# A change to a kernel

A Trainium2 kernel in raw Bass. Each change is traced through the code before it is run; then its result is given, and at the end why.

## The inputs

From the reference program:

~~~python
D_MODEL = 1024
BATCH = 1
SEQ = 256
DEPTH = 1
HEAD_DIM = 64
SWA_Q_HEADS = 8
SWA_KV_HEADS = 2
SWA_GROUP = SWA_Q_HEADS // SWA_KV_HEADS
WINDOW = 128
FOX_HEADS = 4
MLA_HEADS = 4
MLA_Q_RANK = 256
MLA_KV_RANK = 128
MLA_NOPE_DIM = 64
MLA_ROPE_DIM = 32
MLA_V_DIM = 64
ROPE_THETA = 10000.0
REL_BUCKETS = 32
REL_MAX_DIST = 128
D_FF = 2816
CONV_WIDTH = 3
Q_BLOCK = 128
EPS = 1e-6
NEG_INF = -1e30
SWA_WIDTH = SWA_Q_HEADS * HEAD_DIM
FOX_WIDTH = FOX_HEADS * HEAD_DIM
MLA_WIDTH = MLA_HEADS * MLA_V_DIM
MIX_WIDTH = SWA_WIDTH + FOX_WIDTH + MLA_WIDTH
SWA_COLS = (SWA_Q_HEADS + 2 * SWA_KV_HEADS) * HEAD_DIM
FOX_COLS = 3 * FOX_HEADS * HEAD_DIM + FOX_HEADS
MLA_COLS = MLA_Q_RANK + MLA_KV_RANK + MLA_ROPE_DIM
IN_COLS = SWA_COLS + FOX_COLS + MLA_COLS
MLA_QK_DIM = MLA_NOPE_DIM + MLA_ROPE_DIM
GLA_HEADS = 4
GLA_DK = 64
GLA_DV = 128
GLA_KEY_W = GLA_HEADS * GLA_DK
GLA_VAL_W = GLA_HEADS * GLA_DV
GLA_GATE_RANK = 16
GLA_GATE_NORMALIZER = 16.0
GLA_CHUNK = 64
def setup_inputs(seed=0):
    out = dict(first_inputs(seed))
    for name, value in second_inputs(seed + 1).items():
        if name != "x":
            out[name + "_2"] = value
    return out
def setup_inputs(seed=0):
    import zlib
    import numpy as np
    out = dict(_drawn_inputs(seed))
    spreads = {}
    factors = {'swa_sinks': 3.383,
     'b_alpha_2': 4.084,
     'gla_norm_g_2': 3.243,
     'pool_scale_2': 3.422,
     'b_router_group_2': 17.685,
     'b_router_expert_2': 27.131,
     'norm2_g_2': 2.881}
    for name, (base, spread) in spreads.items():
        noise = np.random.default_rng([zlib.crc32(name.encode()), seed]).standard_normal(out[name].shape)
        drawn = base * np.exp(spread * noise) if base else spread * noise
        out[name] = __import__('jax').numpy.asarray(drawn.astype(out[name].dtype))
    for name, factor in factors.items():
        out[name] = (out[name] * factor).astype(out[name].dtype)
    return out
~~~

## The kernel

This version passes the check below. Parts that the changes do not touch are left out, as marked.

~~~python
import math
from contextlib import ExitStack
import numpy as np
import concourse.bass as bass
from concourse import mybir
from concourse.alu_op_type import AluOpType as ALU
P = 128
S = 256
TT = S // P
D = 1024
KD = D // P
HD = 64
SWA_HEADS, SWA_KV, FOX_HEADS, MLA_HEADS = 8, 2, 4, 4
# ... lines 14 to 17 left out
MLA_QK = NOPE + ROPE
# ... lines 19 to 21 left out
FF_CHUNK = 256
# ... lines 23 to 37 left out
CH = 64
MORE = S // CH - 1
TASKS = SLOTS // CH
D_EXP = 256
NORM_PARTS = (2, 4, 2, 2, 2, 2, 2, 2, 2, 8, 2, 1, 1)
WHOLE = (2, 3, 4)
GROUP_SPANS = {2: slice(0, 512), 3: slice(512, 768), 4: slice(768, 1024)}
RING = 6
UNIT = 2048
TAIL = KV_RANK + ROPE + FOX_HEADS
FOX_K = HD + 33
SWA_ORDER = [0, 1, 4, 5, 2, 3, 6, 7]
U_PROJ = 0
U_WOUT = U_PROJ + 8
U_FFN = U_WOUT + 4
U_GLA = U_FFN + 3 * FF_CHUNKS
U_BRANCH = U_GLA + 16
U_WOUT2 = U_BRANCH + 4
# ... lines 56 to 59 left out
        self.at, self.size = {}, 0
    def add(self, name, n):
        self.at[name] = (self.size, self.size + n)
# ... lines 63 to 77 left out
RC = Columns()
# ... lines 79 to 93 left out
        self.engine, self.sem, self.n, self.extra = engine, sem, 0, 0
# ... lines 95 to 102 left out
def build(nc, x_in, units_in, const_in, vec_in, rows_in, small_in, bias_in, out):
# ... lines 104 to 106 left out
    MUL, ADD, SUB, MAX, MIN, EQ, GT = ALU.mult, ALU.add, ALU.subtract, ALU.max, ALU.min, ALU.is_equal, ALU.is_gt
    ds = bass.ds
    mm = nc.tensor.matmul
    ctx = ExitStack()
    with ctx:
        def sb(name, shape, dt=fp32):
# ... lines 113 to 118 stand in the diff
        with nc.sbuf_tensor("rows", [P, RC.size], fp32) as rows:
            pass
        third_low = sb("third_low", [P, UNIT], f32r)
# ... lines 122 to 125 left out
        with nc.sbuf_tensor("HN", [P, TT, D], fp32) as HN:
            pass
        third_high = sb("third_high", [P, UNIT], f32r)
        with nc.sbuf_tensor("HT", [P, KD, S], fp32) as HT:
            pass
        XW = sb("xw", [P, 2, KD, 2 * CH], f32r)
        junk = sb("junk", [P, D])
        RWH, RWL = (sb(f"rank_w_{part}", [P, KD * GLA_RANK], f32r) for part in ("high", "low"))
        ms = sb("ms", [P, len(NORM_PARTS), 8])
        rstd = sb("rstd", [P, len(NORM_PARTS), 8])
# ... lines 136 to 156 stand in the diff
            W = space.enter_context(nc.sbuf_tensor("token_onehot", [P, 2, S], f32r))
            EWH, EWL = parts_tensor("expert_w", (2, UNIT))
# ... lines 159 to 173 left out
        def v_(name, i):
            a = VC[name].start + i
            return vec[:, a:a + 1]
# ... lines 177 to 180 left out
        ident, ones, tri, stri, btri = c_("ident"), c_("ones"), c_("tri"), c_("stri"), c_("btri")
        causal, iota = c_("causal"), c_("iota")
        A = Arena()
# ... lines 184 to 189 left out
        VM = A.tile(TT, MLA_HEADS, HD)
# ... lines 191 to 195 left out
        fz, fabs, fexp, flog = (A.tile(TT, FOX_HEADS) for _ in range(4))
        NS = 3
        SM = A.tile(NS, P + S + 2)
# ... lines 199 to 206 stand in the diff
        AF = A.tile(2, 2, S)
        T2 = A.tile(TT, D)
        assert A.at <= FFN_FLOAT32
# ... lines 210 to 213 left out
        A = Arena(arena[:, 0:FFN_FLOAT32])
        AL = A.tile(S)
        at = A.at
# ... lines 217 to 222 left out
        at = A.at
        QZ = A.tile(2, TT, 2, P)
        T1a, T1b = (arena[:, at + n * 2 * S:at + (n + 1) * 2 * S].rearrange("p (a b) -> p a b", a=2) for n in range(2))
        at = A.at
        PB = A.tile(POOL_G, PAD + S)
        YP = arena[:, at:at + POOL_G * S].rearrange("p (a b) -> p a b", a=POOL_G)
        A = Arena(arena[:, parts_end + 2 * 4 * S + 4 * UNIT:ARENA])
        SP = A.space[:, 0:KD * S].rearrange("p (a b) -> p a b", a=KD)
        V, ST = A.tile(TT, GLA_VAL), A.tile(TT, GLA_HEADS, P)
        A = Arena(ht_space)
        RS = A.space[:, 0:4 * S].rearrange("p (a b) -> p a b", a=4)
        SS, KET = A.tile(3, 2, S), A.tile(TT, GLA_KEY)
        A = Arena(hn_space)
# ... lines 236 to 238 left out
        A = Arena(rows_space)
        UP = A.tile(POOL_G, PAD + S)
        YPH, YPL = (third_low[:, n * 4 * S:(n + 1) * 4 * S].rearrange("p (a b) -> p a b", a=4) for n in range(2))
        A = Arena(arena[:, parts_end:parts_end + 2 * 4 * S])
        PA = A.tile(POOL_G, PAD + S)
        OTH, OTL = (v.rearrange("p a b c -> p (a b) c") for v in (AFH[:, :, :, :], AFL[:, :, :, :]))
        A = Arena()
# ... lines 246 to 251 left out
        NJ = EXPERTS * MORE
# ... lines 253 to 259 left out
        TW = A.tile((MORE + 1) * 2 * EXPERTS)
# ... lines 261 to 264 left out
        x_loaded, const_loaded, vec_loaded, rows_loaded, small_loaded = map(
            sem, ("x_loaded", "const_loaded", "vec_loaded", "rows_loaded", "small_loaded"))
        ident_loaded = sem("ident_loaded")
        unit_loaded = [sem(f"unit_loaded{i}") for i in range(RING)]
        unit_used = sem("unit_used")
        squares_summed, eps_added, rstd_ready = map(sem, ("squares_summed", "eps_added", "rstd_ready"))
        hn_dve, hn_act, tr_done, ht_dve, ht_act = map(sem, ("hn_dve", "hn_act", "tr_done", "ht_dve", "ht_act"))
        x_ready, y_done, t2_ready = sem("x_ready"), sem("y_done"), sem("t2_ready")
        bias_loaded = sem("bias_loaded")
        evac_dve, evac_act = sem("evac_dve"), sem("evac_act")
        lat_hn, lat_tr, lat_ct, lat_up, q_split, qk_rot, qk_tr, qmt_sb, kmt_sb = map(
# ... lines 276 to 282 stand in the diff
        tap_last, gate_conv, gelu_done, act_ready = map(
            sem, ("tap_last", "gate_conv", "gelu_done", "act_ready"))
        al_done, al_sb, z_done, z_abs, z_log, la_ready, bc_done, exps_done = map(
            sem, ("al_done", "al_sb", "z_done", "z_abs", "z_log", "la_ready", "bc_done", "exps_done"))
        rank_hi, rank_lo, ot_hi, ot_lo, yp_hi, yp_lo = map(
            sem, ("rank_hi", "rank_lo", "ot_hi", "ot_lo", "yp_hi", "yp_lo"))
        g_dve, g_act, kend_tr, kend_sb, v_sb, st_done, st_sb, inc_done, states_ready, o_done, ohn_ready = map(
            sem, ("g_dve", "g_act", "kend_tr", "kend_sb", "v_sb", "st_done", "st_sb", "inc_done",
                  "states_ready", "o_done", "ohn_ready"))
        ot_tr, ot_sb, pool_in, pool_sums, pm_ready, pool_done, yp_sb, merged = map(
            sem, ("ot_tr", "ot_sb", "pool_in", "pool_sums", "pm_ready", "pool_done", "yp_sb", "merged"))
# ... lines 294 to 302 left out
        more_loaded, more_xw, more_up, more_silu, more_at, more_tr, more_ae, more_hi, more_lo, more_scattered = map(
            sem, ("more_loaded", "more_xw", "more_up", "more_silu", "more_at", "more_tr", "more_ae", "more_hi",
                  "more_lo", "more_scattered"))
        more_in, more_table, more_table_sb, more_added = map(
            sem, ("more_in", "more_table", "more_table_sb", "more_added"))
        out_ready, out_stored, final_x = sem("out_ready"), sem("out_stored"), sem("final_x")
        up_conv, pool_zero = sem("up_conv"), sem("pool_zero")
        dve_steps, act_steps, pool_steps = sem("dve_steps"), sem("act_steps"), sem("pool_steps")
        block = ctx.enter_context(nc.Block())
        def unit(engine, n, i=0):
            engine.wait_ge(unit_loaded[n % RING], 16 * (n // RING + 1) + 16 * i)
# ... lines 314 to 322 stand in the diff
            return U_EXP if e == 0 else U_EXP - 1 + 3 * e
# ... lines 324 to 329 stand in the diff
                return EWH[:, 1, :], EWL[:, 1, :]
# ... lines 331 to 336 stand in the diff
                e = (n - U_EXP) // 3
# ... lines 338 to 340 left out
        def split_hi(act, n, i=0):
            w = unit(act, n, i)
            if slot_free_at(n) is not None:
                act.wait_ge(unit_used, i * RING + slot_free_at(n))
            nc.scalar.activation(parts_slot(n)[0], w, ACT.Copy).then_inc(hi_ready, 1)
# ... lines 346 to 351 stand in the diff
        @block.sync
        def _(sp):
            sp.dma_start(X[:, :, :], x_in).then_inc(x_loaded, 16)
            sp.dma_start(ident, const_in[:, CC["ident"]]).then_inc(ident_loaded, 16)
# ... lines 356 to 390 left out
        def _(pe):
            busy_with = HT[:, :, :].rearrange("p a b -> p (a b)")
            def stay_busy(count, bank=0, data=busy_with):
                for _ in range(count):
                    mm(psum[:, bank, :], ident, data[:, 0:512], start=True, stop=True)
            def transposes(stage):
                done = stage + 1 + (2 if stage >= 2 else 0)
                pe.wait_ge(hn_dve, done)
                pe.wait_ge(hn_act, done)
                for b in range(KD // 2):
                    for k in range(2):
                        for tt in range(TT):
                            at = k * S + tt * P
                            last = nc.tensor.transpose(psum[:, b, at:at + P],
# ... lines 405 to 432 stand in the diff
                    if ready is not None:
                        pe.wait_ge(ready, max(j + 1, 2))
                    w = unit(pe, n0 + j)
                    for kk in range(2):
                        for tt in range(TT):
                            for n in range(2):
                                last = mm(psum[:, 4 + 2 * tt + n, :], lhs[:, 2 * j + kk, tt * P:(tt + 1) * P],
                                          w[:, kk * D + n * 512:kk * D + n * 512 + 512],
                                          start=j == 0 and kk == 0, stop=j == count - 1 and kk == 1)
                    last.then_inc(unit_used, 1)
            pe.wait_ge(ident_loaded, 16)
# ... lines 444 to 450 stand in the diff
                for qb in range(TT):
# ... lines 452 to 472 left out
            def values(s):
# ... lines 474 to 484 left out
                mm(o[:, 0:HD], PT[:, s % 2, 0, :], v[0], start=True, stop=True)
                mm(o[:, HD:P], PT[:, s % 2, 1, :], v[0], start=True, stop=False)
                mm(o[:, HD:P], PT[:, s % 2, 2, :], v[1], start=False, stop=True).then_inc(pv_done, 1)
# ... lines 488 to 508 stand in the diff
            logits(0)
            token_quarter(6, w, 1)
# ... lines 511 to 517 stand in the diff
            token_quarter(7, w, 1, TAIL)
# ... lines 519 to 523 left out
            turn(2)
# ... lines 525 to 531 stand in the diff
                last = feature_quarter(4, w, q)
# ... lines 533 to 541 left out
            mm(psum[:, 7, S:2 * S], FE[:, 0, :], const[:, CC["tri"].start:CC["ones"].stop], start=True, stop=False)
            mm(psum[:, 7, S + P:2 * S], FE[:, 1, :], tri, start=False, stop=True)
            for tt in range(TT):
# ... lines 545 to 551 stand in the diff
            token_quarter(5, w, 1)
# ... lines 553 to 561 left out
            mm(psum[:, 7, :], CKT[:, 0:P], s_("ukv"), start=True, stop=True).then_inc(lat_up, 1)
# ... lines 563 to 567 left out
            turn(5)
# ... lines 569 to 575 stand in the diff
            turn(6)
            feature_quarter(5, w, 1)
# ... lines 578 to 581 left out
            feature_quarter(5, w, 3).then_inc(unit_used, 1)
            pe.wait_ge(s_read, SWA_HEADS)
            pe.wait_ge(qk_rot, 1)
            for tt in range(TT):
                for h in range(MLA_HEADS):
# ... lines 587 to 593 stand in the diff
            pe.wait_ge(hn_dve, 2)
            pe.wait_ge(hn_act, 2)
            pe.wait_ge(pt_sb, SWA_HEADS)
# ... lines 597 to 600 left out
            logits(8)
# ... lines 602 to 610 stand in the diff
            pe.wait_ge(evac_act, 4)
# ... lines 612 to 622 left out
            out_quarter(0, w, 3).then_inc(unit_used, 1)
# ... lines 624 to 630 stand in the diff
            logits(14)
# ... lines 632 to 641 left out
            pe.wait_ge(hn_dve, 3)
            pe.wait_ge(hn_act, 3)
# ... lines 644 to 653 stand in the diff
            pe.wait_ge(hn_dve, 4)
# ... lines 655 to 676 stand in the diff
                    for half in range(2):
                        for k in range(KD):
                            if first and g == 0 and half == 0 and k % 2 == 0:
                                pe.wait_ge(ht_lo, k // 2 + 1)
# ... lines 681 to 700 left out
            with pe.Fori(0, (FF_CHUNKS - 3) // 2) as i:
                for c in (2, 3):
                    ffn_up(c + 1, U_FFN + 2 + 3 * c, i)
                    ffn_down(c, U_FFN + 4 + 3 * c, i, ready=i * 2 + (c + 1))
            ffn_down(FF_CHUNKS - 1, U_FFN + 3 * FF_CHUNKS - 1, ready=FF_CHUNKS, final=True)
            stay_busy(12, 2)
            transposes(3)
            pe.wait_ge(rank_lo, 1)
            for k in range(KD):
                if k % 2 == 0:
                    pe.wait_ge(ht_lo, KD // 2 + k // 2 + 1)
# ... lines 712 to 934 left out
        def _(act):
            step = Chain(act, act_steps)
            def mean_squares(event, parts, ready=None):
                assert len(parts) == NORM_PARTS[event]
                at = D
                for n, part in enumerate(parts):
# ... lines 941 to 947 left out
                    nc.scalar.activation(junk[:, at:at + size], part, ACT.Square, scale=size ** -0.5,
                                         accum_out=ms[:, event, n:n + 1]).then_inc(squares_summed, 1)
# ... lines 950 to 955 stand in the diff
                for b in (1, 3):
                    act.wait_ge(tr_done, 4 * (stage - (stage >= 2)) + b + 1)
                    for k in range(2):
                        last = nc.scalar.activation(HT[:, 2 * b + k, :], psum[:, b, k * S:(k + 1) * S], ACT.Copy,
                                                    scale=v_(gain, 2 * b + k))
# ... lines 961 to 970 stand in the diff
                                     bias=nmax[:, s, 0:1], accum_out=psums[:, s, 0:1])
# ... lines 972 to 978 left out
            def group_squares(event, groups):
                act.wait_ge(o_sb, groups)
# ... lines 981 to 1009 stand in the diff
# ... lines 1010 to 1019 left out
# ... lines 1020 to 1039 stand in the diff
            act.wait_ge(fox_pads, 1)
# ... lines 1041 to 1073 stand in the diff
                    split_hi(act, U_FFN + 2 + 3 * c, i)
                act.wait_ge(unit_used, i * 6 + (U_FFN + 1 + 3 * c if c else U_FFN + 2))
# ... lines 1076 to 1085 left out
                nc.scalar.activation(G[:, c % 2], U[:, c % 2, 0:2, :], ACT.Gelu_apprx_tanh).then_inc(gelu_done, 1)
# ... lines 1087 to 1094 left out
            split_hi(act, U_GLA)
# ... lines 1096 to 1102 stand in the diff
            split_hi(act, U_GLA + 2)
# ... lines 1104 to 1156 left out
            for m in (1, 3, 5, 7):
                act.wait_ge(xs_done, m + 1)
                nc.scalar.activation(XS[:, m, 0:SLOTS], psum[:, m % 4, :], ACT.Copy,
                                     scale=v_("norm2", m)).then_inc(xs_act, 1)
# ... lines 1161 to 1176 left out
            def high_results(par, weight):
                return nc.scalar.activation(YH[:, par, :], psum[:, 2:4, :].rearrange("p a b -> p (a b)"), ACT.Copy,
                                            scale=TW[:, ds(weight, 1)])
# ... lines 1180 to 1237 left out
        def _(pool):
# ... lines 1239 to 1292 left out
        def _(dve):
            step = Chain(dve, dve_steps)
            V_ = nc.vector
            tt_op, ts_op, stt = V_.tensor_tensor, V_.tensor_scalar, V_.scalar_tensor_tensor
# ... lines 1297 to 1307 left out
            def take_transposes(stage, gain):
                for b in (0, 2):
                    dve.wait_ge(tr_done, 4 * (stage - (stage >= 2)) + b + 1)
                    for k in range(2):
                        last = ts_op(HT[:, 2 * b + k, :], psum[:, b, k * S:(k + 1) * S], v_(gain, 2 * b + k), None, MUL)
                last.then_inc(ht_dve, 1)
            def add_branch(event, row):
                add_eps(event)
                for tt in range(TT):
                    roots_ready(event, tt + 1)
                    stt(T2[:, tt, :], psum[:, 4 + 2 * tt:6 + 2 * tt, :].rearrange("p a b -> p (a b)"),
# ... lines 1319 to 1324 stand in the diff
            V_.memset(QF[FOX_K - 1:FOX_K], -HD ** 0.5)
# ... lines 1326 to 1333 stand in the diff
                    dve.wait_ge(pt_done, s - NS + 1)
                ends = b[:, 0:P + S + 2:P + S + 1]
                if s < SWA_HEADS:
                    V_.tensor_copy(ends, r_("sinks")[:, s:s + 1].to_broadcast([P, 2]))
                else:
                    V_.memset(ends, NEG)
                dve.wait_ge(s_done, s + 1)
                scale = MLA_QK ** -0.5 if SWA_HEADS <= s < SWA_HEADS + MLA_HEADS else HD ** -0.5
                stt(b[:, 1:P + S + 1], psum[:, s % 2, 0:P + S], scale, bias[:, s, :] if s < SWA_HEADS else causal,
                    MUL, ADD).then_inc(s_read, 1)
                dve.wait_ge(s_read, s + 1)
                V_.tensor_reduce(nmax[:, s, 0:1], b[:, 0:P + 1], AX.X, MAX, negate=True)
                V_.tensor_reduce(nmax[:, s, 1:2], b[:, P + 1:P + S + 2], AX.X, MAX, negate=True).then_inc(mx_ready, 1)
# ... lines 1347 to 1353 left out
                last.then_inc(o_sb, 1)
# ... lines 1355 to 1375 stand in the diff
            for tt in range(TT):
                ts_op(CQ[:, tt, :], CQ[:, tt, :], rstd[:, 1, tt:tt + 1], None, MUL)
# ... lines 1378 to 1381 left out
            stt(FE[:, :, 0:P:32], fz, 0.0, flog, MIN, SUB).then_inc(flf_ready, 1)
            V_.tensor_copy(QR[:, :, MLA_HEADS, :], CK[:, :, P:P + ROPE])
            take_outputs(0)
            dve.wait_ge(unit_used, U_PROJ + 5)
            V_.tensor_copy(QA[:, 2:4, :], proj_bank(4)).then_inc(evac_dve, 1)
            dve.wait_ge(lat_tr, 1)
            for k in range(2):
                ts_op(CQT[:, k, :], psum[:, 6, k * S:(k + 1) * S], v_("q_lat", k), None, MUL)
            dve.wait_ge(lat_tr, 2)
# ... lines 1391 to 1396 stand in the diff
                last = V_.tensor_copy(KF[FOX_K - 1:FOX_K, f, :], FT[32 * f:32 * f + 1, :])
            last.then_inc(fk_sb, 1)
            def take_latents(tt):
# ... lines 1400 to 1402 left out
                return V_.tensor_copy(VM[:, tt], kv[:, :, NOPE:])
            take_latents(0)
# ... lines 1405 to 1410 stand in the diff
            lo, hi = QR[:, :, :, 0:HALF], QR[:, :, :, HALF:ROPE]
# ... lines 1412 to 1426 left out
            dve.wait_ge(unit_used, U_PROJ + 7)
# ... lines 1428 to 1467 stand in the diff
                    split_lo(dve, U_FFN + 2 + 3 * c, i)
# ... lines 1469 to 1496 left out
            tt_op(RWL[:, :], s_("a_low"), RWH[:, :].bitcast(fp32), SUB).then_inc(rank_lo, 1)
            split_lo(dve, U_GLA)
# ... lines 1499 to 1505 stand in the diff
            for t_ in (UP, PA, PB):
# ... lines 1507 to 1513 left out
            stt(zabs, z2, -1.0, z2, MUL, MAX).then_inc(z_abs, 1)
# ... lines 1515 to 1678 left out
            shape = [P, TASKS, NJ]
# ... lines 1680 to 1833 left out
def kernel(**inputs):
# ... lines 1835 to 1845 left out
    F = FOX_HEADS * HD
# ... lines 1847 to 1849 left out
    mixed = np.concatenate([*(np.arange(h * HD, (h + 1) * HD) for h in SWA_ORDER), np.arange(a_width + F, D),
# ... lines 1851 to 1857 left out
    q, k, v, r, low, pool, gg, gp = np.split(w, np.cumsum(widths)[:-1], axis=1)
# ... lines 1859 to 1898 left out
~~~

## The check

Each version is built for the chip and then run in the instruction-level simulator with its race detector on. The run must end, and the outputs must be finite and agree with the reference within bounds. A version can fail by a data race, a semaphore race, a deadlock, NaN or inf, wrong values, a read of memory that it has not written, or a refusal by the build. The simulator fills memory that was never written with NaN and refuses most reads of bytes that still belong to an earlier tile.

## Change 1, to the kernel above

~~~diff
--- before.py
+++ after.py
@@ -113,6 +113,8 @@
             return ctx.enter_context(nc.sbuf_tensor(name, shape, dt))
         def sem(name):
             return ctx.enter_context(nc.semaphore(name))
+        with nc.sbuf_tensor("ring_low", [P, RING, UNIT], f32r) as ring_low:
+            pass
         ring = sb("ring", [P, RING, UNIT])
         const = sb("const", [P, CC.size])
         vec = sb("vec", [P, VC.size])
@@ -136,21 +138,26 @@
         mse = ms
         neghalf = sb("neghalf", [P, 8])
         ARENA = 22528
-        FFN_FLOAT32, EXPERTS_FLOAT32 = 6144, 11776
+        FFN_FLOAT32, EXPERTS_FLOAT32, ATTENTION_FLOAT32 = 6144, 11776, ARENA - 2 * UNIT
         starti = sb("starti", [P, EXPERTS], i32)
         taski = sb("taski", [P, 5 * TASKS], i32)
         totali = sb("totali", [P, 1], i32)
         psum = ctx.enter_context(nc.psum_tensor("psum", [P, 8, 512], fp32))
         with nc.sbuf_tensor("arena", [P, ARENA], fp32) as arena:
             pass
+        def parts_of(space, name, shape):
+            return [space.enter_context(nc.sbuf_tensor(f"{name}_{part}", [P, *shape], f32r)) for part in ("high", "low")]
         with ExitStack() as space:
             def parts_tensor(name, shape):
-                return [space.enter_context(nc.sbuf_tensor(f"{name}_{part}", [P, *shape], f32r))
-                        for part in ("high", "low")]
+                return parts_of(space, name, shape)
             space.enter_context(nc.sbuf_tensor("ffn_float32", [P, FFN_FLOAT32], fp32))
             HTH, HTL = parts_tensor("ht", (KD, S))
             AFH, AFL = parts_tensor("af", (2, 2, S))
             FWH, FWL = parts_tensor("ffn_w", (2, UNIT))
+        with ExitStack() as space:
+            MIXH, MIXL = parts_of(space, "mixed", (KD, S))
+            space.enter_context(nc.sbuf_tensor("attention_float32", [P, ATTENTION_FLOAT32 - 2 * KD * S], fp32))
+            PWH = space.enter_context(nc.sbuf_tensor("proj_w_high", [P, 2, UNIT], f32r))
         with ExitStack() as space:
             space.enter_context(nc.sbuf_tensor("experts_float32", [P, EXPERTS_FLOAT32], fp32))
             YH = space.enter_context(nc.sbuf_tensor("weighted", [P, 2, D], f32r))
@@ -199,8 +206,9 @@
         PT = A.tile(2, 3, P)
         O = A.tile(TT, D)
         nmax, psums, rsum = A.tile(HEADS, 2), A.tile(HEADS, 2), A.tile(HEADS, 2)
-        assert A.at <= ARENA - KD * S
-        MIXT = arena[:, ARENA - KD * S:ARENA].rearrange("p (a b) -> p a b", a=KD)
+        assert A.at <= ATTENTION_FLOAT32 and SWA_HEADS * (P + S) + 4 * S >= 2 * KD * S
+        XTH = XW[:, :, :, :].rearrange("p a k n -> p (a k n)").rearrange("p (k n) -> p k n", k=KD)
+        XTL = third_high[:, :].rearrange("p (k n) -> p k n", k=KD)
         A = Arena()
         U = A.tile(2, 4, S)
         G = A.tile(2, 2, S)
@@ -276,7 +284,8 @@
             sem, ("lat_hn", "lat_tr", "lat_ct", "lat_up", "q_split", "qk_rot", "qk_tr", "qmt_sb", "kmt_sb"))
         fz_ready, flog_ready, flf_ready, ft_sb, fq_sb, fk_sb, fox_pads = map(
             sem, ("fz_ready", "flog_ready", "flf_ready", "ft_sb", "fq_sb", "fk_sb", "fox_pads"))
-        group_tr, gt_dve, gt_act = map(sem, ("group_tr", "gt_dve", "gt_act"))
+        group_tr, mix_hi, mix_lo = map(sem, ("group_tr", "mix_hi", "mix_lo"))
+        xt_hi, xt_lo = sem("xt_hi"), sem("xt_lo")
         s_done, s_read, mx_ready, exp_done, pt_done, pt_sb, pv_done, o_sb = map(
             sem, ("s_done", "s_read", "mx_ready", "exp_done", "pt_done", "pt_sb", "pv_done", "o_sb"))
         hi_ready, lo_ready, ht_hi, ht_lo, af_parts = map(sem, ("hi_ready", "lo_ready", "ht_hi", "ht_lo", "af_parts"))
@@ -314,9 +323,9 @@
             return ring[:, n % RING, :]
         def splits(n):
             if n < U_WOUT2:
-                return n - U_FFN + 1
+                return n + 1
             k = n - U_EXP
-            return U_WOUT2 - U_FFN + k + 1 - max(k - 1, 0) // 3
+            return U_WOUT2 + k + 1 - max(k - 1, 0) // 3
         def splits_per_turn(n):
             return RING if n < U_WOUT2 else 4
         def gate_of(e):
@@ -324,6 +333,8 @@
         def down_of(e):
             return UNITS - 1 if e == EXPERTS - 1 else U_EXP + 4 + 3 * e
         def parts_slot(n):
+            if n < U_FFN:
+                return PWH[:, n % 2, :], ring_low[:, n % RING, :]
             if n < U_WOUT2:
                 return FWH[:, n % 2, :], FWL[:, n % 2, :]
             if n != U_EXP and (n - U_EXP) % 3 != 2:
@@ -331,6 +342,8 @@
             e = (n - U_EXP + 1) // 3
             return (EWH[:, 0, :], EWL[:, 0, :]) if e % 2 == 0 else (third_high[:, :], third_low[:, :])
         def slot_free_at(n):
+            if n < U_FFN:
+                return n - 1 if n >= 2 else None
             if n < U_WOUT2:
                 return n - 1 if n >= U_FFN + 2 else None
             if n != U_EXP and (n - U_EXP) % 3 != 2:
@@ -346,6 +359,8 @@
         def split_lo(dve, n, i=0):
             dve.wait_ge(hi_ready, i * splits_per_turn(n) + splits(n))
             h, l = parts_slot(n)
+            if n == U_FFN + 1:
+                dve.wait_ge(unit_used, U_FFN - 1)
             nc.vector.tensor_tensor(l, ring[:, n % RING, :], h.bitcast(fp32), SUB).then_inc(lo_ready, 1)
         def proj_bank(i):
             return psum[:, i % 8, :].rearrange("p (a b) -> p a b", a=2)
@@ -405,28 +420,33 @@
                                                        HN[:, tt, (2 * b + k) * P:(2 * b + k + 1) * P], ident)
                     last.then_inc(tr_done, 1)
             def ht_ready(stage):
-                times = {0: 1, 4: 2}[stage]
-                pe.wait_ge(ht_dve, times)
-                pe.wait_ge(ht_act, times)
-            def feature_quarter(bank, w, q):
+                pe.wait_ge(ht_dve, 1)
+                pe.wait_ge(ht_act, 1)
+            def feature_quarter(bank, w, q, first=False):
                 half = q // 2
                 for k in range(4 * (q % 2), 4 * (q % 2) + 4):
-                    last = mm(psum[:, bank, half * S:half * S + S], w[:, k * FF_CHUNK + half * P:k * FF_CHUNK + half * P + P],
-                              HT[:, k, :], start=k == 0, stop=k == KD - 1)
+                    if first and q < 2 and k % 2 == 0:
+                        pe.wait_ge(xt_lo, k // 2 + 1)
+                    a = k * FF_CHUNK + half * P
+                    last = by_parts(psum[:, bank, half * S:half * S + S], [v[:, a:a + P] for v in w],
+                                    (XTH[:, k, :], XTL[:, k, :]), k == 0, k == KD - 1)
                 return last
             def token_quarter(bank, w, q, n=256):
                 tt = q // 2
                 for k in range(4 * (q % 2), 4 * (q % 2) + 4):
-                    last = mm(psum[:, bank, tt * S:tt * S + n], HT[:, k, tt * P:(tt + 1) * P],
-                              w[:, k * FF_CHUNK:k * FF_CHUNK + n], start=k == 0, stop=k == KD - 1)
+                    a = k * FF_CHUNK
+                    last = by_parts(psum[:, bank, tt * S:tt * S + n], [v[:, k, tt * P:(tt + 1) * P] for v in (XTH, XTL)],
+                                    [v[:, a:a + n] for v in w], k == 0, k == KD - 1)
                 return last
             def key_value_unit(bank, w):
                 for q in range(2):
-                    feature_quarter(bank, w, q)
+                    feature_quarter(bank, w, q, first=True)
                 for tt in range(TT):
                     for k in range(KD):
-                        last = mm(psum[:, bank, S + tt * P:S + (tt + 1) * P], HT[:, k, tt * P:(tt + 1) * P],
-                                  w[:, k * FF_CHUNK + P:k * FF_CHUNK + 2 * P], start=k == 0, stop=k == KD - 1)
+                        a = k * FF_CHUNK + P
+                        last = by_parts(psum[:, bank, S + tt * P:S + (tt + 1) * P],
+                                        [v[:, k, tt * P:(tt + 1) * P] for v in (XTH, XTL)],
+                                        [v[:, a:a + P] for v in w], k == 0, k == KD - 1)
                 return last
             def rows_out(n0, count, lhs, ready=None):
                 for j in range(count):
@@ -444,7 +464,14 @@
             pe.wait_ge(x_loaded, 16)
             stay_busy(3, 4, X[:, 0, :])
             transposes(0)
-            ht_ready(0)
+            def parts(n, i=0):
+                pe.wait_ge(lo_ready, i * splits_per_turn(n) + splits(n))
+                return parts_slot(n)
+            def by_parts(o, l, r, start, stop):
+                pairs = ((0, 0), (0, 1), (1, 0))[0:2 * len(l) - 1]
+                for a, b in pairs:
+                    last = mm(o, l[a], r[b], start=start and (a, b) == pairs[0], stop=stop and (a, b) == pairs[-1])
+                return last
             def logits(s):
                 if s >= 2:
                     pe.wait_ge(s_read, s - 1)
@@ -488,21 +515,22 @@
             def group_transposes(k, bank, half=0):
                 for tt in range(TT):
                     at = half * S + tt * P
-                    last = nc.tensor.transpose(psum[:, bank, at:at + P], HN[:, tt, k * P:(k + 1) * P], ident)
+                    last = nc.tensor.transpose(psum[:, bank, at:at + P], O[:, tt, k * P:(k + 1) * P], ident)
                 last.then_inc(group_tr, 1)
             def out_quarter(j, w, q):
                 kk, tt = q // 2, 1 - q % 2
                 for n in range(2):
-                    last = mm(psum[:, 4 + 2 * tt + n, :], MIXT[:, 2 * j + kk, tt * P:(tt + 1) * P],
-                              w[:, kk * D + n * 512:kk * D + n * 512 + 512],
-                              start=j == 0 and kk == 0, stop=j == 3 and kk == 1)
+                    a = kk * D + n * 512
+                    last = by_parts(psum[:, 4 + 2 * tt + n, :],
+                                    [v[:, 2 * j + kk, tt * P:(tt + 1) * P] for v in (MIXH, MIXL)],
+                                    [v[:, a:a + 512] for v in w], j == 0 and kk == 0, j == 3 and kk == 1)
                 return last
-            key_value_unit(4, unit(pe, U_PROJ)).then_inc(unit_used, 1)
-            w = unit(pe, U_PROJ + 1)
+            key_value_unit(4, parts(U_PROJ)).then_inc(unit_used, 1)
+            w = parts(U_PROJ + 1)
             for q in range(4):
                 last = feature_quarter(5, w, q)
             last.then_inc(unit_used, 1)
-            w = unit(pe, U_PROJ + 2)
+            w = parts(U_PROJ + 2)
             token_quarter(6, w, 0)
             pe.wait_ge(evac_act, 1)
             pe.wait_ge(evac_dve, 1)
@@ -511,7 +539,7 @@
             logits(1)
             token_quarter(6, w, 2)
             token_quarter(6, w, 3).then_inc(unit_used, 1)
-            w = unit(pe, U_PROJ + 3)
+            w = parts(U_PROJ + 3)
             token_quarter(7, w, 0, TAIL)
             turn(0)
             logits(2)
@@ -525,7 +553,7 @@
             token_quarter(7, w, 3, TAIL).then_inc(unit_used, 1)
             values(2)
             turn(3)
-            w = unit(pe, U_PROJ + 4)
+            w = parts(U_PROJ + 4)
             feature_quarter(4, w, 0)
             values(3)
             for q in range(1, 4):
@@ -545,7 +573,7 @@
                 last = nc.tensor.transpose(psum[:, 7, tt * P:(tt + 1) * P], CK[:, tt, 0:P], ident)
             last.then_inc(lat_tr, 1)
             uq = s_("uq").rearrange("p (k n) -> p k n", k=2)
-            w = unit(pe, U_PROJ + 5)
+            w = parts(U_PROJ + 5)
             token_quarter(5, w, 0)
             pe.wait_ge(evac_dve, 3)
             logits(4)
@@ -569,7 +597,7 @@
             logits(7)
             pe.wait_ge(q_split, 1)
             mm(psum[:, 4, :], CKT[:, P:S], s_("ukv"), start=True, stop=True).then_inc(lat_up, 1)
-            w = unit(pe, U_PROJ + 6)
+            w = parts(U_PROJ + 6)
             pe.wait_ge(evac_act, 3)
             feature_quarter(5, w, 0)
             values(5)
@@ -587,7 +615,7 @@
                     nc.tensor.transpose(psum[0:MLA_QK, tt, h * P:(h + 1) * P], QM[:, tt, h, :], ident)
                     last = nc.tensor.transpose(psum[0:MLA_QK, 6 + tt, h * P:(h + 1) * P], KM[:, tt, h, :], ident)
             last.then_inc(qk_tr, 1)
-            w = unit(pe, U_PROJ + 7)
+            w = parts(U_PROJ + 7)
             pe.wait_ge(evac_dve, 4)
             feature_quarter(5, w, 0)
             feature_quarter(5, w, 1)
@@ -602,9 +630,8 @@
             feature_quarter(5, w, 2)
             logits(9)
             feature_quarter(5, w, 3).then_inc(unit_used, 1)
-            pe.wait_ge(gt_dve, 1)
-            pe.wait_ge(gt_act, 1)
-            w = unit(pe, U_WOUT)
+            pe.wait_ge(mix_lo, 4)
+            w = parts(U_WOUT)
             out_quarter(0, w, 0)
             turn(8)
             logits(10)
@@ -624,7 +651,7 @@
             values(10)
             turn(11)
             logits(13)
-            w = unit(pe, U_WOUT + 1)
+            w = parts(U_WOUT + 1)
             out_quarter(1, w, 0)
             values(11)
             turn(12)
@@ -644,10 +671,9 @@
             pe.wait_ge(s_read, HEADS)
             for k in range(2):
                 group_transposes(4 + k, k)
-            w = unit(pe, U_WOUT + 2)
+            w = parts(U_WOUT + 2)
             values(15)
-            pe.wait_ge(gt_dve, 2)
-            pe.wait_ge(gt_act, 2)
+            pe.wait_ge(mix_lo, 6)
             for q in range(4):
                 last = out_quarter(2, w, q)
             last.then_inc(unit_used, 1)
@@ -655,22 +681,13 @@
             pe.wait_ge(hn_act, 4)
             for k in range(2):
                 group_transposes(6 + k, k)
-            w = unit(pe, U_WOUT + 3)
-            pe.wait_ge(gt_dve, 3)
-            pe.wait_ge(gt_act, 3)
+            w = parts(U_WOUT + 3)
+            pe.wait_ge(mix_lo, 8)
             for q in range(4):
                 last = out_quarter(3, w, q)
             last.then_inc(unit_used, 1)
             stay_busy(12)
             transposes(2)
-            def parts(n, i=0):
-                pe.wait_ge(lo_ready, i * splits_per_turn(n) + splits(n))
-                return parts_slot(n)
-            def by_parts(o, l, r, start, stop):
-                pairs = ((0, 0), (0, 1), (1, 0))[0:2 * len(l) - 1]
-                for a, b in pairs:
-                    last = mm(o, l[a], r[b], start=start and (a, b) == pairs[0], stop=stop and (a, b) == pairs[-1])
-                return last
             def ffn_up(c, n0, i=0, first=False):
                 for g in range(2):
                     w = parts(n0 + g, i)
@@ -950,6 +967,8 @@
                     at += size
             def norm(event, stage, ready=None):
                 mean_squares(event, [X[:, tt, :] for tt in range(TT)], ready)
+                if event == 0:
+                    split_hi(act, U_PROJ)
                 act.wait_ge(rstd_ready, roots_before(event) + 2)
                 nc.scalar.activation(HN[:, 1, :], X[:, 1, :], ACT.Copy, scale=rstd[:, event, 1:2]).then_inc(hn_act, 1)
             def take_transposes(stage, gain):
@@ -961,10 +980,18 @@
                 last.then_inc(ht_act, 1)
             def copy(out_, in_):
                 return nc.scalar.activation(out_, in_, ACT.Copy)
+            def high_tokens(stage, gain, dst, done):
+                for b in range(KD // 2):
+                    act.wait_ge(tr_done, 4 * (stage - (stage >= 2)) + b + 1)
+                    for k in range(2):
+                        last = nc.scalar.activation(dst[:, 2 * b + k, :], psum[:, b, k * S:(k + 1) * S], ACT.Copy,
+                                                    scale=v_(gain, 2 * b + k))
+                    last.then_inc(done, 1)
             act.wait_ge(x_loaded, 16)
             norm(0, 0)
             act.wait_ge(vec_loaded, 16)
-            take_transposes(0, "attn_pre")
+            high_tokens(0, "attn_pre", XTH, xt_hi)
+            split_hi(act, U_PROJ + 1)
             def exps(s):
                 act.wait_ge(mx_ready, s + 1)
                 nc.scalar.activation(SM[:, s % NS, 0:P + 1], SM[:, s % NS, 0:P + 1], ACT.Exp,
@@ -981,29 +1008,35 @@
                 mean_squares(event, [O[:, tt, GROUP_SPANS[event]] for tt in range(TT)])
             def group_scale(event):
                 act.wait_ge(rstd_ready, roots_before(event + 1))
-                nc.scalar.activation(HN[:, 1, GROUP_SPANS[event]], O[:, 1, GROUP_SPANS[event]], ACT.Copy,
-                                     scale=rstd[:, event, 1:2]).then_inc(hn_act, 1)
-            def group_gain(k, bank, half):
-                return nc.scalar.activation(MIXT[:, k, :], psum[:, bank, half * S:(half + 1) * S], ACT.Copy,
-                                            scale=v_("group", k))
+                o = O[:, 1, GROUP_SPANS[event]]
+                nc.scalar.activation(o, o, ACT.Copy, scale=rstd[:, event, 1:2]).then_inc(hn_act, 1)
+            def group_high(k, bank, half=0):
+                act.wait_ge(group_tr, k + 1 + (k + 1) % 2 * (k < 4))
+                nc.scalar.activation(MIXH[:, k, :], psum[:, bank, half * S:(half + 1) * S], ACT.Copy,
+                                     scale=v_("group", k)).then_inc(mix_hi, 1)
             act.wait_ge(unit_used, U_PROJ + 1)
             copy(KA, psum[:, 4, 0:S])
             copy(VA, psum[:, 4, S:2 * S].rearrange("p (a b) -> p a b", a=TT)).then_inc(evac_act, 1)
+            split_hi(act, U_PROJ + 2)
+            split_hi(act, U_PROJ + 3)
             exps(0)
             exps(1)
             act.wait_ge(unit_used, U_PROJ + 3)
+            split_hi(act, U_PROJ + 4)
             copy(CQ, proj_bank(6)).then_inc(evac_act, 1)
             take_probs(0)
             exps(2)
             take_probs(1)
             exps(3)
             take_probs(2)
+            split_hi(act, U_PROJ + 5)
             take_probs(3)
             act.wait_ge(evac_dve, 2)
             mean_squares(1, [*(proj_bank(6)[:, tt, :] for tt in range(TT)), *(CK[:, tt, 0:P] for tt in range(TT))])
             act.wait_ge(fz_ready, 1)
             step(nc.scalar.activation(fexp, fabs, ACT.Exp, scale=-1.0))
             nc.scalar.activation(flog, fexp, ACT.Ln, bias=1.0).then_inc(flog_ready, 1)
+            split_hi(act, U_PROJ + 6)
             act.wait_ge(ft_sb, 1)
             act.wait_ge(fox_pads, 1)
             for f in range(FOX_HEADS):
@@ -1020,20 +1053,21 @@
             exps(6)
             act.wait_ge(unit_used, U_PROJ + 6)
             copy(VF, proj_bank(5)).then_inc(evac_act, 1)
+            split_hi(act, U_PROJ + 7)
             take_probs(5)
             exps(7)
             take_probs(6)
             take_probs(7)
             group_squares(2, 2)
+            split_hi(act, U_WOUT)
             act.wait_ge(qk_tr, 1)
             for tt in range(TT):
                 last = copy(KMT[0:MLA_QK, :, tt * P:(tt + 1) * P],
                             psum[0:MLA_QK, 6 + tt, :].rearrange("p (h n) -> p h n", h=MLA_HEADS))
             last.then_inc(kmt_sb, 1)
             group_scale(2)
-            act.wait_ge(group_tr, 4)
-            group_gain(2, 2, 0)
-            group_gain(3, 2, 1).then_inc(gt_act, 1)
+            for k in range(4):
+                group_high(k, (4, 2)[k // 2], k % 2)
             exps(8)
             exps(9)
             act.wait_ge(unit_used, U_PROJ + 8)
@@ -1041,33 +1075,30 @@
             for odd in range(2):
                 last = copy(KF[0:HD, odd::2, :], proj_bank(5)[HD * odd:HD * odd + HD])
             last.then_inc(evac_act, 1)
+            split_hi(act, U_WOUT + 1)
             for s in range(8, HEADS):
                 take_probs(s)
                 if s == 12:
                     group_squares(3, 3)
                 if s + 2 < HEADS:
                     exps(s + 2)
+                if s == 10:
+                    split_hi(act, U_WOUT + 2)
                 if s == 13:
                     group_scale(3)
-            act.wait_ge(group_tr, 6)
-            group_gain(5, 1, 0).then_inc(gt_act, 1)
+            for k in range(2):
+                group_high(4 + k, k)
+            split_hi(act, U_WOUT + 3)
             group_squares(4, 4)
             group_scale(4)
-            act.wait_ge(group_tr, 8)
-            group_gain(7, 1, 0).then_inc(gt_act, 1)
+            for k in range(2):
+                group_high(6 + k, k)
             for n in range(2):
                 split_hi(act, U_FFN + n)
             act.wait_ge(unit_used, U_FFN)
             mean_squares(5, [psum[:, 4 + 2 * tt:6 + 2 * tt, :].rearrange("p a b -> p (a b)") for tt in range(TT)])
-            def high_tokens(stage, gain):
-                for b in range(KD // 2):
-                    act.wait_ge(tr_done, 4 * (stage - (stage >= 2)) + b + 1)
-                    for k in range(2):
-                        last = nc.scalar.activation(HTH[:, 2 * b + k, :], psum[:, b, k * S:(k + 1) * S], ACT.Copy,
-                                                    scale=v_(gain, 2 * b + k))
-                    last.then_inc(ht_hi, 1)
             norm(6, 2, 1)
-            high_tokens(2, "ffn_pre")
+            high_tokens(2, "ffn_pre", HTH, ht_hi)
             c0, cb = VC["conv"].start, VC["conv_b"].start
             def ffn(c, i=0):
                 if c < FF_CHUNKS - 1:
@@ -1096,7 +1127,7 @@
             act.wait_ge(unit_used, U_GLA)
             mean_squares(7, [psum[:, 4 + 2 * tt:6 + 2 * tt, :].rearrange("p a b -> p (a b)") for tt in range(TT)])
             norm(8, 3, 3)
-            high_tokens(3, "norm1")
+            high_tokens(3, "norm1", HTH, ht_hi)
             split_hi(act, U_GLA + 1)
             act.wait_ge(al_done, 1)
             copy(AL[0:GLA_RANK, :], psum[0:GLA_RANK, 4, 0:S]).then_inc(al_sb, 1)
@@ -1319,6 +1350,13 @@
                         rstd[:, event, tt:tt + 1], r_(row), MUL, MUL).then_inc(t2_ready, 1)
                     dve.wait_ge(t2_ready, 2 * (event == 7) + tt + 1)
                     tt_op(X[:, tt, :], X[:, tt, :], T2[:, tt, :], ADD).then_inc(x_ready, 1)
+            def low_tokens(done, gain, dst, high, hi_sem, lo_sem):
+                for b in range(KD // 2):
+                    dve.wait_ge(hi_sem, done + b + 1)
+                    for k in (2 * b, 2 * b + 1):
+                        last = stt(dst[:, k, :], psum[:, b, (k % 2) * S:(k % 2 + 1) * S], v_(gain, k),
+                                   high[:, k, :].bitcast(fp32), MUL, SUB)
+                    last.then_inc(lo_sem, 1)
             V_.memset(QF[HD:FOX_K], 0.0)
             V_.memset(KF[HD:FOX_K], 0.0)
             step(V_.memset(FE, 0.0))
@@ -1326,8 +1364,12 @@
             V_.memset(KF[HD:HD + 1], HD ** 0.5).then_inc(fox_pads, 1)
             dve.wait_ge(x_loaded, 16)
             norm(0)
+            split_lo(dve, U_PROJ)
             dve.wait_ge(vec_loaded, 16)
-            take_transposes(0, "attn_pre")
+            dve.wait_ge(tr_done, 4)
+            low_tokens(0, "attn_pre", XTL, XTH, xt_hi, xt_lo)
+            split_lo(dve, U_PROJ + 1)
+            split_lo(dve, U_PROJ + 2)
             def maxima(s):
                 b = SM[:, s % NS, :]
                 if s >= NS:
@@ -1355,21 +1397,28 @@
             def group_scale(event):
                 add_eps(event)
                 roots_ready(event)
-                ts_op(HN[:, 0, GROUP_SPANS[event]], O[:, 0, GROUP_SPANS[event]], rstd[:, event, 0:1], None, MUL
-                      ).then_inc(hn_dve, 1)
-            def group_gain(k, bank, half):
-                return ts_op(MIXT[:, k, :], psum[:, bank, half * S:(half + 1) * S], v_("group", k), None, MUL)
+                o = O[:, 0, GROUP_SPANS[event]]
+                ts_op(o, o, rstd[:, event, 0:1], None, MUL).then_inc(hn_dve, 1)
+            def group_low(k, bank, half=0):
+                dve.wait_ge(mix_hi, k + 1 + (k + 1) % 2 * (k < 4))
+                stt(MIXL[:, k, :], psum[:, bank, half * S:(half + 1) * S], v_("group", k),
+                    MIXH[:, k, :].bitcast(fp32), MUL, SUB).then_inc(mix_lo, 1)
             dve.wait_ge(unit_used, U_PROJ + 2)
             V_.tensor_copy(QA[:, 0:2, :], proj_bank(5)).then_inc(evac_dve, 1)
             dve.wait_ge(rows_loaded, 16)
             dve.wait_ge(bias_loaded, 16)
-            for s in range(4):
-                maxima(s)
+            split_lo(dve, U_PROJ + 3)
+            maxima(0)
+            maxima(1)
+            split_lo(dve, U_PROJ + 4)
+            maxima(2)
+            maxima(3)
             dve.wait_ge(unit_used, U_PROJ + 4)
             V_.tensor_copy(CK, proj_bank(7)[:, :, 0:TAIL]).then_inc(evac_dve, 1)
             dve.wait_ge(evac_dve, 2)
             step(tt_op(fz, CK[:, :, P + ROPE:TAIL], r_("forget").unsqueeze(1).to_broadcast([P, TT, FOX_HEADS]), ADD))
             stt(fabs, fz, -1.0, fz, MUL, MAX).then_inc(fz_ready, 1)
+            split_lo(dve, U_PROJ + 5)
             add_eps(1)
             roots_ready(1)
             dve.wait_ge(evac_act, 2)
@@ -1391,6 +1440,7 @@
             ts_op(CKT, psum[:, 7, 0:S], v_("kv_lat", 0), None, MUL).then_inc(lat_ct, 1)
             V_.tensor_copy(FT, psum[:, 7, S:2 * S]).then_inc(ft_sb, 1)
             maxima(4)
+            split_lo(dve, U_PROJ + 6)
             maxima(5)
             dve.wait_ge(ft_sb, 1)
             for f in range(FOX_HEADS):
@@ -1405,6 +1455,7 @@
             maxima(6)
             maxima(7)
             step(take_latents(1))
+            split_lo(dve, U_PROJ + 7)
             dve.wait_ge(const_loaded, 16)
             dve.wait_ge(q_split, 2)
             nh = MLA_HEADS + 1
@@ -1428,40 +1479,39 @@
             for odd in range(2):
                 last = V_.tensor_copy(QF[0:HD, odd::2, :], proj_bank(5)[HD * odd:HD * odd + HD])
             last.then_inc(evac_dve, 1)
+            split_lo(dve, U_WOUT)
             dve.wait_ge(qk_tr, 1)
             for tt in range(TT):
                 last = V_.tensor_copy(QMT[0:MLA_QK, :, tt * P:(tt + 1) * P],
                                       psum[0:MLA_QK, tt, :].rearrange("p (h n) -> p h n", h=MLA_HEADS))
             last.then_inc(qmt_sb, 1)
             group_scale(2)
-            dve.wait_ge(group_tr, 2)
-            group_gain(0, 4, 0)
-            group_gain(1, 4, 1).then_inc(gt_dve, 1)
-            for s in range(8, 14):
+            for k in range(4):
+                group_low(k, (4, 2)[k // 2], k % 2)
+            maxima(8)
+            maxima(9)
+            split_lo(dve, U_WOUT + 1)
+            for s in range(10, 13):
                 maxima(s)
+            split_lo(dve, U_WOUT + 2)
+            maxima(13)
             take_outputs(2)
             maxima(14)
             group_scale(3)
             maxima(15)
-            dve.wait_ge(group_tr, 5)
-            group_gain(4, 0, 0).then_inc(gt_dve, 1)
+            for k in range(2):
+                group_low(4 + k, k)
             take_outputs(3)
             group_scale(4)
-            dve.wait_ge(group_tr, 7)
-            group_gain(6, 0, 0).then_inc(gt_dve, 1)
+            split_lo(dve, U_WOUT + 3)
+            for k in range(2):
+                group_low(6 + k, k)
             for n in range(2):
                 split_lo(dve, U_FFN + n)
             add_branch(5, "attn_post")
             dve.wait_ge(x_ready, 2)
             norm(6)
-            def low_tokens(done, gain):
-                for b in range(KD // 2):
-                    dve.wait_ge(ht_hi, done + b + 1)
-                    for k in (2 * b, 2 * b + 1):
-                        last = stt(HTL[:, k, :], psum[:, b, (k % 2) * S:(k % 2 + 1) * S], v_(gain, k),
-                                   HTH[:, k, :].bitcast(fp32), MUL, SUB)
-                    last.then_inc(ht_lo, 1)
-            low_tokens(0, "ffn_pre")
+            low_tokens(0, "ffn_pre", HTL, HTH, ht_hi, ht_lo)
             c0 = VC["conv"].start
             def ffn(c, i=0):
                 if c < FF_CHUNKS - 1:
@@ -1499,7 +1549,7 @@
             add_branch(7, "ffn_post")
             dve.wait_ge(x_ready, 4)
             norm(8)
-            low_tokens(KD // 2, "norm1")
+            low_tokens(KD // 2, "norm1", HTL, HTH, ht_hi, ht_lo)
             split_lo(dve, U_GLA + 1)
             V_.memset(QZ, 0.0)
             V_.memset(ST, 0.0)
~~~

### Trace

1. The diff, in order.
- `ring_low` (f32r) is allocated and released just before `ring`, so both share bytes.
- `ATTENTION_FLOAT32` = 22528 − 4096 = 18432. `MIXH`, `MIXL` and `PWH` overlay the arena.
- `XTH` is a view of `XW`, and `XTL` a view of `third_high`.
- `gt_*` is replaced by `mix_hi`/`mix_lo`; `xt_hi`/`xt_lo` are new.
- `splits`, `parts_slot`, `slot_free_at` and `split_lo` now cover units 0 to 11.
- PE: projection and output matmuls become `by_parts`; group transposes read `O`; `ht_ready` waits for 1.
- ACT and DVE: `high_tokens`/`low_tokens` now serve stage 0 too, new `group_high`/`group_low`, in-place `group_scale`, and inserted splits.

2. Arena map, in floats.
- Attention: `MIXH` 0–2048, `MIXL` 2048–4096, filler 4096–18432, `PWH` slot 0 18432–20480, slot 1 20480–22528.
- FFN: floats 0–6144, `HTH`/`HTL` to 10240, `AFH`/`AFL` to 12288, `FWH` 12288–16384, `FWL` slot 0 16384–18432, slot 1 18432–20480.
- `FWL` slot 1, written for unit 13, falls on `PWH` slot 0, last read by unit 10. Can DVE overwrite it early? `split_lo` has `if n == U_FFN + 1: dve.wait_ge(unit_used, U_FFN - 1)`, which is 11, and unit 10's release is the 11th. This closes.

3. Does `FWH`, or `FWL` slot 0, overwrite live `O`, `PT` or `SM`? ACT reaches `split_hi(act, U_FFN + n)` only after `group_high(7, 1)`, which waits `group_tr` 8. By then PE has finished every transpose out of `O`, and `values(15)` before that. DVE follows through `hi_ready`.

4. `MIXH`/`MIXL` cover 0–4096. The assertion `SWA_HEADS * (P + S) + 4 * S >= 2 * KD * S` reads 3072 + 1024 = 4096, matching bias and `QA` as the first tiles; their declarations are left out. The first write follows `group_tr` 2. That follows `hn_dve` 2, after `maxima(7)` and `logits(7)`, the last uses of bias and `QA`. The bound `A.at <= ATTENTION_FLOAT32` rests on left-out tile lines, so its total cannot be formed.

5. `XTL` is `third_high`, allocated after `HN` was released, so it sits on `HN` (2048 floats each). Could DVE write it while PE still transposes `HN`? `dve.wait_ge(tr_done, 4)` precedes `low_tokens`. Later scaled groups no longer use `HN`; they stay in `O`. The next `HN` write is `norm(6)`, behind `unit_used` 12. Closed.

6. `XTH` is `XW`, 2·8·128 = 2048 floats, on the bytes of the released `HT`. `stay_busy(12)` reads `HT` although stage 0 no longer writes it by that name. The bytes hold `XTH`, written by ACT and ordered before PE by `xt_lo`, so they are not NaN. `ht_dve`/`ht_act` now count only stage 4, which agrees with the wait for 1.

7. Token parts. For b = 0..3 ACT waits `tr_done` b+1, writes two `XTH` rows and raises `xt_hi`. DVE waits `xt_hi` b+1 before reading the same bank, so the two never meet in it. PE's first quarter waits `xt_lo` 1 and 2, its second 3 and 4. All four banks are therefore free before the logits reuse banks 0 and 1.

8. In-place low weights. `split_lo` writes `ring_low[:, n % RING, :]` from the same bytes of `ring`. ACT's read of them is covered by `hi_ready` n+1, and PE waits `lo_ready` n+1. The unit release follows PE. ACT and DVE both split 0,1,2,…,11,12,13 in order, so `n + 1` is the count, and the later formula shifts by the same 12. `PWH` reuse waits `unit_used` n−1, meaning unit n−2 is consumed.

9. Deadlock test, early units. ACT: hi 0, tokens, hi 1, `unit_used` 1, hi 2, hi 3 (needs 2). DVE: lo 0, low tokens, lo 1, lo 2, then `unit_used` 2. Unit 1 needs only lo 1, so hi 3 comes. DVE lo 4 comes after `maxima(1)`; hi 4 comes after `exps(1)` and `unit_used` 3, which PE reaches after `logits(1)`. Hi 5 needs used 4, released before `values(2)`. Hi 6 needs used 5, after `values(3)`, fed by `take_probs(3)` ahead of it. No cycle.

10. Middle and last. Hi 8 waits `o_sb` 2 and used 7. No `take_outputs(1)` stands between `split_lo(dve, U_WOUT)` and `group_scale(2)`, so it precedes that split. Lo 9 follows `maxima(9)`; hi 9 needs used 8, released after `logits(9)`. Hi 10 follows `exps(12)` and needs used 9, released at `out_quarter(0, w, 3)` before `values(10)`; lo 10 comes after `maxima(12)`. Hi 11 needs used 10, and lo 11 follows `group_scale(4)`, while PE waits for it only after unit 10. No cycle.

11. Group banks. `group_high` waits k=0,1 → 2; k=2,3 → 4; then 5,6,7,8. `group_low` waits `mix_hi` by the same formula, so ACT has finished both halves of bank 4 before DVE reads it. PE refills banks 4–7 after `mix_lo` 4, and banks 0 and 1 after 6. The Trainium skill's page on PSUM says any two engines on one bank and quadrant collide, even reading; these waits keep them apart.

12. In-place `O`. ACT squares both token tiles first; DVE scales tile 0 after `roots_ready`, ACT tile 1 after `rstd_ready`. PE transposes after both `hn` counts. `take_outputs` for later groups writes other columns. `transposes(2)` still expects 5: one plus three groups plus `norm(6)`.

13. Accumulation. `by_parts` sets start only on pair (0,0) of the first k. Each half of a bank is finished before the next half starts, so the skill's PSUM rule, that `first_mm` clears the bank's bits and not its data, does no harm. Operands are f32r on both sides, and each `stt` has one PSUM tensor input.

14. Forecast: no fault was found. The riskiest access is the write of `FWL` slot 1 over `PWH` slot 0, closed by the `unit_used` wait for `U_FFN - 1`. The remaining doubt is the unprinted arena total and tile order. The version is expected to pass.

Verdict before the run: it passes the check (chance of passing: 85 in 100).

### Result

The version read memory that it had not written, or went out of bounds.

~~~text
RuntimeError: Attempt to read data for sbuf tensor HT (id: 17) accessed memory that's potentially conflicting with
  - xw (line 113, 
~~~

## Trying a fix

The message, cut after `xw (line 113,`, refuses a read of `HT` (id 17) at bytes held by `xw`; line 113 belongs to `xw`, allocated through `sb`. `XTH` is a view of `XW`, on bytes of the released `HT`. Change 1 replaced the stage 0 writes of `HT` by `high_tokens(0, "attn_pre", XTH, xt_hi)`, but `busy_with` still names `HT`. The first printed default read, `stay_busy(12)` before `transposes(2)`, comes before any stage 4 write. Step 6 saw this read but only ruled out NaN; order does not change the owner. The filler needs 512 initialised fp32 columns that nobody rewrites while it may still read them. `X` would race with `add_branch`. `const` holds `ident` (128) and `causal` (384), likely disjoint. Rebinding the default also mends `stay_busy(12, 2)` and any left-out default call.

~~~diff
--- before.py
+++ after.py
@@ -405,5 +405,5 @@
         @block.tensor
         def _(pe):
-            busy_with = HT[:, :, :].rearrange("p a b -> p (a b)")
+            busy_with = const
             def stay_busy(count, bank=0, data=busy_with):
                 for _ in range(count):
~~~

The filler no longer reads `HT`. `const` is loaded before both printed default calls: DVE waits `const_loaded` before `maxima(8)`, and PE waits `s_read` for all `HEADS` before the filler. Space and semaphore counts stay as they are. The products of both printed default calls are finite and are overwritten by the transposes. Remaining risks are a left-out default call before the load, a left-out reader of `HT`, or a later fault hidden by this one. Chance of passing: 83 in 100.

The patched version passed the check.

The run confirms that the patched version passes this check; it was not run on a chip. The filler's products are discarded, so the program computes what it did before and only the check is quieted. Change 1 stays whole. That `const` spans 512 loaded columns rested partly on left-out lines. One edit rebinds every default call, so no call was tested alone. The other place is the calls themselves, each with its own operand.

## Why change 1 failed

The deciding rule is the check's own: most reads of bytes that still belong to another tile are refused, whatever their order or contents, and this matmul's read is one of them. Before the change, DVE wrote those bytes under the filler's own name through `take_transposes(0, "attn_pre")`, which protected the default operand.

By the printed code the read in `stay_busy(12)` would not harm a chip: PE has already waited for `xt_lo` 4, the data is finite, and `transposes(2)` overwrites bank 0.

The trace in hindsight. Step 6 went wrong. It found the exact place: "`stay_busy(12)` reads `HT` although stage 0 no longer writes it by that name". It then closed it with "The bytes hold `XTH`, written by ACT and ordered before PE by `xt_lo`, so they are not NaN".

That tests for unwritten memory and ordering. The check states a further condition, ownership of the bytes, and step 6 did not apply it, although it had already noted that the two tensors share them.

Step 14 therefore named the wrong riskiest access; the `FWL` over `PWH` overlap was protected, as step 2 showed. Its doubt about the arena total and the tile order was not borne out either, since the patched version passed with both unchanged.

To carry over. When a change moves a write from one tensor name to another that shares its bytes, list every remaining read of the old name, warm-up fillers included. Test each for ownership under this checker as well as for order and finite contents.
